# Hybrid layer step with gated linear attention, convolution and mixture-of-experts

A Trainium2 kernel in raw Bass, and a series of changes to it. Each change is traced through the code, then its result is given.

SP streams weights as units into an eight-slot ring; PE multiplies each unit, raises `used`, and SP refills a slot only after that count. PE, ACT, DVE and Pool run separate programs for the modulation segments, attention, convolution, router and experts, and hand-written semaphores order every shared SBUF buffer and PSUM bank. DVE turns the router's choice into the `steps` table, whose rows give the expert, block count, block offset and run flag of each step. In `for_steps` PE gathers tokens with one-hot matmuls and runs the expert's matmuls; each step's result reaches `acc` one step later, through PE's `combine` and DVE's `add`, and the last step's result in the tail. The tail scales `acc`, adds the residual, normalises and stores it.

## The inputs

The reference program's inputs, by name, type and shape:

~~~text
x_prompt: float32 [1, 128, 2048]
x_sample: float32 [1, 128, 2048]
state_gla: float32 [1, 1, 2, 4, 128, 256]
c: float32 [1, 2048]
c_ctx: float32 [2048]
w_mod: float32 [1, 2048, 12288]
b_mod: float32 [1, 12288]
w_in: float32 [1, 2048, 5152]
w_gate_up: float32 [1, 2, 16, 512]
b_gate: float32 [1, 2, 512]
gla_norm_g: float32 [1, 1024]
w_dw: float32 [1, 31, 1024]
b_dw: float32 [1, 1024]
conv_ln_g: float32 [1, 1024]
conv_ln_b: float32 [1, 1024]
w_out: float32 [1, 2048, 2048]
ln1_g: float32 [1, 2048]
ln1_b: float32 [1, 2048]
ln2_g: float32 [1, 2048]
ln2_b: float32 [1, 2048]
w_router: float32 [2048, 16]
b_router: float32 [16]
w_e_gate: float32 [1, 16, 2048, 1024]
w_e_up: float32 [1, 16, 2048, 1024]
w_e_down: float32 [1, 16, 1024, 2048]
~~~

## The kernel

This version passes the check below. Parts that the changes do not touch are left out, as marked.

~~~python
from contextlib import ExitStack
import concourse.bass as bass
from concourse import mybir
ALU = mybir.AluOpType
ACT = mybir.ActivationFunctionType
F32 = mybir.dt.float32
I32 = mybir.dt.int32
U32 = mybir.dt.uint32
AX = mybir.AxisListType
P = 128
G = 2
D = 2048
KT = D // P
BANK = 512
NQ = D // BANK
HEADS, DK, DV = 4, 128, 256
HALF = 64
CAP = 128
BLK = 32
NBLK = CAP // BLK
GLA_W = CONV_W = 1024
CC = CONV_W // P
TAPS, PAD = 31, 15
RANK = 16
NE, NGRP, PER = 16, 4, 4
FF = 1024
FT = FF // P
EPS = 1e-5
ALPHA = 2.0 ** 0.25
TAU = 16.0
QSCALE = DK ** -0.5
SLOTS = 8
UNIT = 2048
SEG_UNITS = KT
PASS_UNITS = 8
PASSES_IN = 5
PASS_COL = (4128, 3104, 0, 1024, 2048)
Z_COL = 3072
GATE_BANKS = {1: (1, 2), 0: (2, 3)}
U_BANKS = (5, 6, 0, 5)
BACK_BANKS = ((6, 0), (1, 6))
H2T_BANKS = (0, 1, 2, 7)
STEP_UNITS = 24
PRE_UNITS = 6 * SEG_UNITS + (PASSES_IN + 2) * PASS_UNITS
MAX_EXTRA = G * P * 2 // (CAP + 1)
NSTEP = NE + MAX_EXTRA
C_ID, C_INCF, C_RESTF, C_INCB, C_RESTB, C_BEFORE, C_ONES, C_IOTA, C_SEL = [P * i for i in range(9)]
C_SUM = C_SEL + 8 * P
C_KEY = C_SUM + 2
C_J = C_KEY + 32
C_EXP = C_J + 16 * MAX_EXTRA
C_OFF = C_EXP + NSTEP + 1
C_END = C_OFF + NSTEP + 1
def hybrid_step(nc, x_prompt, x_sample, state_gla, c, c_ctx, w_mod, b_mod, w_in, w_gate_up, b_gate,
# ... lines 55 to 57 left out
    with ExitStack() as ctx:
        def sb(name, shape, dt=F32):
            return ctx.enter_context(nc.sbuf_tensor(name, shape, dt))
        def sem(name):
            return ctx.enter_context(nc.semaphore(name))
        ps = [ctx.enter_context(nc.psum_tensor(f"bank{i}", [P, BANK], F32)) for i in range(8)]
# ... lines 64 to 123 left out
        UW = P + 2 * PAD
# ... lines 125 to 130 left out
        XT = part(work, 0, KT, CAP)
# ... lines 132 to 187 left out
        pch = sem("pool_chain")
        wmod2, win2, wout2 = w_mod[0], w_in[0], w_out[0]
        def pass_bank(p, i):
            return (4 * p + i) % 7
        def pass_end(p):
            return 2 * SEG_UNITS + PASS_UNITS + 2 * PASS_UNITS * p - (1 if p else 0)
        def seg_slice(q):
            return slice(32 * q, 32 * q + 32)
        def for_steps(eng, expert, blocks, full):
            eng.wait_ge(tab_rdy, 1)
            with eng.Fori(0, NSTEP) as t:
                go = eng.value_load(steps[0:1, 3, bass.ds(t, 1)], min_val=0, max_val=1)
                with eng.If(go > 0):
                    nb = eng.value_load(steps[0:1, 1, bass.ds(t, 1)], min_val=1, max_val=NBLK)
                    b0 = eng.value_load(steps[0:1, 2, bass.ds(t, 1)], min_val=0, max_val=NBLK * NSTEP)
                    expert(t, b0)
                    for v in range(1, NBLK + 1):
                        with eng.If(nb == v):
                            if v < NBLK:
                                blocks(t, b0, v)
                            else:
                                full(t, b0)
        block = ctx.enter_context(nc.Block())
        @block.sync
        def _(sp):
            n = 0
            def unit(dst, src):
                nonlocal n
                if n >= SLOTS:
                    sp.wait_ge(used, n - SLOTS + 1)
                sp.dma_start(dst, src).then_inc(slot[n % SLOTS], 16)
                n += 1
            def segment(s, kts=range(KT)):
                for kt in kts:
                    unit(ring[:, n % SLOTS, :], wmod2[kt * P:(kt + 1) * P, s * D:(s + 1) * D])
            def first_mod(qb):
                for s in range(2):
                    for u in range(4):
                        unit(ring[:, n % SLOTS, :].rearrange("p (i n) -> p i n", i=4),
                             wmod2[u * 512:(u + 1) * 512, s * D + qb * BANK:s * D + (qb + 1) * BANK]
                             .rearrange("(i p) n -> p i n", i=4))
            def wide_pass(w, col, us=range(PASS_UNITS), seg=None, kt0=0):
                for i, u in enumerate(us):
                    unit(ring[:, n % SLOTS, :].rearrange("p (i n) -> p i n", i=2),
                         w[u * 256:(u + 1) * 256, col:col + 1024].rearrange("(i p) n -> p i n", i=2))
                    if seg is not None:
                        segment(seg, [kt0 + i])
            first_mod(0)
            for qb in range(1, NQ):
                first_mod(qb)
                wide_pass(win2, PASS_COL[0], (2 * qb - 2, 2 * qb - 1))
            wide_pass(win2, PASS_COL[0], (6, 7))
            for p in range(1, PASSES_IN):
                wide_pass(win2, PASS_COL[p], seg=2 + (p - 1) // 2, kt0=8 * ((p - 1) % 2))
            segment(4)
            wide_pass(wout2, 0)
            wide_pass(wout2, 1024)
            segment(5)
            def expert(t, e):
                for i in range(STEP_UNITS):
                    sl = i % SLOTS
                    r = i // 2
                    if i < 16:
                        w = w_e_gate if i % 2 == 0 else w_e_up
                        src = w[0, e, r * 256:(r + 1) * 256, :].rearrange("(i p) n -> p i n", i=2)
                        dst = ring[:, sl, :].rearrange("p (i n) -> p i n", i=2)
                    else:
                        src = w_e_down[0, e, (i - 16) * P:(i - 15) * P, :]
                        dst = ring[:, sl, :]
                    sp.wait_ge(used, t * STEP_UNITS + (PRE_UNITS + i - SLOTS + 1))
                    sp.dma_start(dst, src).then_inc(slot[sl], 16)
            with sp.Fori(0, NE) as e:
                expert(e, e)
            sp.wait_ge(tab_rdy, 2)
            with sp.Fori(0, MAX_EXTRA) as j:
                go = sp.value_load(steps[0:1, 3, bass.ds(j + NE, 1)], min_val=0, max_val=1)
                eo = sp.value_load(steps[0:1, 0, bass.ds(j + NE, 1)], min_val=0, max_val=NE - 1)
                with sp.If(go > 0):
                    expert(j + NE, eo)
        @block.gpsimd
        def _(pool):
            for t in (condT[:, :, :], modrow[:, :, :], lnrow[:, :, :], wgu, attnT, uT):
                nc.gpsimd.memset(t, 0.0).then_inc(s_zero, 1)
            nc.gpsimd.memset(zT, 1.0).then_inc(s_zero, 1)
            def gates(g):
                for d in range(2):
                    pool.wait_ge(gate_out, 4 * (1 - g) + 2 * d + 2)
                    nc.gpsimd.tensor_tensor(gg[:, g, d, :], gg[:, g, d, :], grelu[:, d, :], ALU.add).then_inc(gate_rdy, 1)
            def add_segment(s):
                pool.wait_ge(seg_out, s - 1)
                nc.gpsimd.tensor_tensor(modrow[:, s - 2, :], modrow[:, s - 2, :], segrow, ALU.add).then_inc(seg_add, 1)
            gates(1)
            pool.wait_ge(s_bmod, 32)
            add_segment(2)
            gates(0)
            add_segment(3)
            pool.wait_ge(ln_v, 2)
            nc.gpsimd.memset(acc, 0.0).then_inc(st_add, 8)
            nc.gpsimd.memset(wselT, 0.0).then_inc(st_wT, 1)
            pool.wait_ge(h2_rdy, 2)
            nc.gpsimd.memset(ye, 0.0).then_inc(bk_y, 1)
            pool.wait_ge(lg_ps, 2)
            nc.gpsimd.memset(yf, 0.0).then_inc(bk_yf, 64)
            pool.wait_ge(xn_rdy, 2)
            pool.wait_ge(s_lnb, 32)
            for g in range(G):
                nc.gpsimd.tensor_tensor(xres[:, g, :], xres[:, g, :], lng, ALU.mult).then_inc(pch, 1)
            for g in range(G):
                pool.wait_ge(pch, g + 1)
                nc.gpsimd.tensor_tensor(xres[:, g, :], xres[:, g, :], lnb, ALU.add).then_inc(x1_rdy, 1)
            for g in range(G):
                pool.wait_ge(x1_rdy, g + 1)
                nc.gpsimd.tensor_scalar(xres[:, g, :], xres[:, g, :], ALPHA, None, ALU.mult).then_inc(pch, 1)
            pool.wait_ge(added, 1)
            for q in range(NQ):
                cs = slice(q * BANK, (q + 1) * BANK)
                pool.wait_ge(g2_ev, NQ + q + 1)
                nc.gpsimd.tensor_tensor(acc[:, 1, cs], acc[:, 1, cs], g2b[:, 1, cs], ALU.mult).then_inc(t_g2f, 1)
                pool.wait_ge(t_g2f, q + 1)
                pool.wait_ge(pch, 2 * G)
                nc.gpsimd.tensor_tensor(acc[:, 1, cs], acc[:, 1, cs], xres[:, 1, cs], ALU.add).then_inc(t_base, 1)
            pool.wait_ge(s_ln2, 32)
            pool.wait_ge(t_nrm, 1)
            nc.gpsimd.tensor_tensor(acc[:, 0, :], acc[:, 0, :], lng, ALU.mult).then_inc(t_gain, 1)
            pool.wait_ge(t_gain, 1)
            nc.gpsimd.tensor_tensor(acc[:, 0, :], acc[:, 0, :], lnb, ALU.add).then_inc(t_out[0], 1)
        @block.scalar
        def _(act):
            n = 0
            def link(ins):
                nonlocal n
                n += 1
                ins.then_inc(ach, 1)
                act.wait_ge(ach, n)
# ... lines 322 to 365 left out
            def gates(g, banks):
                if g == 0:
                    act.wait_ge(gate_rdy, 2)
                for d in range(2):
                    dst = gg[:, g, d, :]
                    act.wait_ge(gate_ps, 2 * (1 - g) + d + 1)
                    nc.scalar.activation(grelu[:, d, :], ps[banks[d]][:, :], ACT.Relu, scale=-1.0).then_inc(gate_out, 1)
                    link(nc.scalar.activation(dst, ps[banks[d]][:, :], ACT.Abs))
                    link(nc.scalar.activation(dst, dst, ACT.Exp, scale=-1.0))
                    nc.scalar.activation(dst, dst, ACT.Ln, bias=ones[:, 0:1]).then_inc(gate_out, 1)
# ... lines 376 to 450 left out
            for g in range(G):
                nc.scalar.activation(rt[:, 1, g * NE:(g + 1) * NE], rt[:, 0, g * NE:(g + 1) * NE], ACT.Exp,
                                     bias=small[:, 44 + g:45 + g], accum_out=small[:, 48 + g:49 + g]).then_inc(lexp, 1)
            def expert(t, b0):
                pass
            def blocks(t, b0, v):
                act.wait_ge(used, t * STEP_UNITS + (PRE_UNITS + 16))
                for b in range(v):
                    if b >= 2:
                        act.wait_ge(bk_h, b0 + (b - 1))
                    nc.scalar.activation(hs[:, b % 2, :], ps[b][:, 0:256], ACT.Silu).then_inc(bk_hs, 1)
                act.wait_ge(st_cmb, t * 8 + 8)
                act.wait_ge(st_wN, t + 1)
                nc.scalar.copy(wselT, wselN).then_inc(st_wT, 1)
                act.wait_ge(used, t * STEP_UNITS + (PRE_UNITS + 24))
                act.wait_ge(bk_yf, b0 * 64 + 64)
                for b in range(v):
                    nc.scalar.copy(ye[:, b, :], ps[4 + b][:, :]).then_inc(bk_y, 1)
                    act.wait_ge(bk_y, b0 + (b + 2))
                    for q in range(4):
                        act.dma_start(yf[seg_slice(b), q * BANK:(q + 1) * BANK],
                                      ye[seg_slice(q), b, :]).then_inc(bk_yf, 16)
            def full(t, b0):
                act.wait_ge(used, t * STEP_UNITS + (PRE_UNITS + 16))
                for hf in range(2):
                    if hf:
                        act.wait_ge(bk_h, b0 + 2)
                    nc.scalar.activation(hs1, ps[hf][:, :], ACT.Silu).then_inc(bk_hs, 2)
                act.wait_ge(st_cmb, t * 8 + 8)
                act.wait_ge(st_wN, t + 1)
                nc.scalar.copy(wselT, wselN).then_inc(st_wT, 1)
                act.wait_ge(used, t * STEP_UNITS + (PRE_UNITS + 24))
                for q in range(2):
                    nc.scalar.copy(yf[:, q * BANK:(q + 1) * BANK], ps[4 + q][:, :]).then_inc(bk_y, 2)
            for_steps(act, expert, blocks, full)
            act.wait_ge(x1_rdy, 2)
            act.dma_start(lng, ln2_g[0].partition_broadcast(P)).then_inc(s_ln2, 16)
            act.dma_start(lnb, ln2_b[0].partition_broadcast(P)).then_inc(s_ln2, 16)
            for j in range(G * NQ):
                g, q = divmod(j, NQ)
                act.wait_ge(g2_ps, j + 1)
                nc.scalar.copy(g2b[:, g, q * BANK:(q + 1) * BANK], ps[4 + j % 2][:, :]).then_inc(g2_ev, 1)
            for g in range(G):
                act.wait_ge(t_var, g + 1)
                nc.scalar.activation(small[:, 40 + g:41 + g], small[:, 37 + 2 * g:38 + 2 * g], ACT.Sqrt,
                                     bias=small[:, 63:64]).then_inc(t_sd, 1)
            act.wait_ge(t_out[0], 1)
            act.dma_start(y_prompt[0], acc[:, 0, :]).then_inc(out_s, 16)
            for i in range(2):
                cs = slice(i * D // 2, (i + 1) * D // 2)
                act.wait_ge(t_out[1], i + 1)
                act.dma_start(y_sample[0, :, cs], acc[:, 1, cs]).then_inc(out_s, 16)
            act.wait_ge(out_s, 48)
        @block.tensor
        def _(pe):
# ... lines 506 to 517 left out
            last.then_inc(tap_ps, 1)
            def seg_units(bank, kts):
                nonlocal n
                for kt in kts:
                    arrive()
                    for q in range(NQ):
                        last = mm(ps[bank][seg_slice(q), :], condT[:, kt, :],
                                  ring[:, n % SLOTS, q * BANK:(q + 1) * BANK], start=(kt == 0), stop=(kt == KT - 1))
                    last.then_inc(used, 1)
                    n += 1
# ... lines 528 to 596 left out
            def gates(g, banks):
                for d in range(2):
                    mm(ps[banks[d]][:, :], zT[:, g * P:(g + 1) * P], wgu[:, d, :], start=True, stop=True).then_inc(gate_ps, 1)
# ... lines 600 to 644 left out
                        else:
                            pe.wait_ge(back_ev, 1)
                        for cc in range(CC):
                            last = tr(ps[BACK_BANKS[g][cc // 4]][:, (cc % 4) * P:(cc % 4 + 1) * P], convacc[:, cc, g, :], ident)
                        last.then_inc(back_ps, 1)
                    if p == 3 and u == 1:
                        pe.wait_ge(ev[2], 4)
                        gates(0, GATE_BANKS[0])
                wide_pass([pass_bank(p, i) for i in range(4)], before=free_bank, after=after)
            def half_segment(k):
                seg_units(0, range(4 * k, 4 * k + 4))
            def decays(gi, g):
                if gi == 0:
                    pe.wait_ge(gate_rdy, 4)
                    pe.wait_ge(ev[4], 4)
                    pe.wait_ge(seg_out, 2)
                else:
                    pe.wait_ge(o_rdy, 4)
                    pe.wait_ge(kv_ev, 8)
                for d in range(2):
                    for h in range(HEADS):
                        last = mm(ps[2 + d][:, h * P:(h + 1) * P], gg[:, g, d, h * P:(h + 1) * P], incl[d],
                                  start=True, stop=True)
                    last.then_inc(a_ps, 1)
                for d in range(2):
                    mm(ps[4 + d][:, :], rest[d], gg[:, g, d, :], start=True, stop=True).then_inc(a_ps, 1)
                for i in range(2):
                    for h in range(HEADS):
                        last = tr(ps[6 + i][:, h * P:(h + 1) * P], qk[:, g, i * 512 + h * P:i * 512 + (h + 1) * P], ident)
                    last.then_inc(a_ps, 1)
            def kv(g, chunk, signal):
                for d in range(2):
                    r = slice(HALF * chunk[d], HALF * chunk[d] + HALF)
                    for h in range(HEADS):
                        last = mm(ps[4 + 2 * d + h // 2][:, (h % 2) * DV:(h % 2 + 1) * DV],
                                  kdec[r, d, h * P:(h + 1) * P], vv[r, g, h * DV:(h + 1) * DV], start=True, stop=True)
                        if h % 2:
                            last.then_inc(signal, 1)
            def scores(gi, g):
                pe.wait_ge(a_rdy, 8 * (gi + 1))
                for d in range(2):
                    for h in range(HEADS):
                        last = mm(ps[2 + d][:, h * P:(h + 1) * P], kTt[:, d, h, :], qTt[:, d, h, :],
                                  start=True, stop=True)
                    last.then_inc(at_ps, 1)
                kv(g, (0, 1), kv_ps)
            def outputs(gi, g):
                pe.wait_ge(at_ev, 2 * (gi + 1))
                pe.wait_ge(kv_ev, 8 if gi == 0 else 12)
                if g == 1:
                    pe.wait_ge(s_s0, 16)
# ... lines 696 to 709 left out
            def conv_transposed(i):
                g = i // 2
                if i:
                    pe.wait_ge(cT_ev, 4 * i)
                for k in range(4):
                    cc = 4 * (i % 2) + k
                    last = tr(ps[1][:, k * P:(k + 1) * P], cn[:, g, cc * P:(cc + 1) * P], ident)
                last.then_inc(cT_ps, 1)
            pe.wait_ge(back_ev, 2)
            decays(0, 1)
            conv_transposed(0)
            half_segment(0)
            conv_transposed(1)
            half_segment(1)
            conv_transposed(2)
            scores(0, 1)
            conv_transposed(3)
            half_segment(2)
            outputs(0, 1)
            half_segment(3)
            decays(1, 0)
            scores(1, 0)
            pe.wait_ge(kv_ev, 12)
            kv(0, (1, 0), kv2_ps)
            outputs(1, 0)
            pe.wait_ge(o_rdy, 8)
            pe.wait_ge(fin_rdy, 8)
            for i in range(G * 8):
                g, kt = divmod(i, 8)
                last = tr(ps[2 + i // 4][:, (i % 4) * P:(i % 4 + 1) * P], vv[:, g, kt * P:(kt + 1) * P], ident)
                if i % 4 == 3:
# ... lines 741 to 743 left out
            wide_pass([4, 5, 6, 7])
            pe.wait_ge(m_ev, 4)
            seg_units(3, range(0, 8))
            for g in range(G):
                pe.wait_ge(h2_rdy, g + 1)
                for b in range(4):
                    if g:
# ... lines 751 to 755 left out
                seg_units(3, (range(8, 10), range(10, 11))[g])
                if g == 0:
                    pe.wait_ge(s_wr, 32)
                pe.wait_ge(h2T_v, 2 * (g + 1))
                pe.wait_ge(h2T_s, 2 * (g + 1))
                for kt in range(KT):
                    last = mm(ps[4][:, g * NE:(g + 1) * NE], hT[:, kt, g * P:(g + 1) * P], wr[:, kt, :],
                              start=(kt == 0), stop=(kt == KT - 1))
                last.then_inc(lg_ps, 1)
            seg_units(3, range(11, 16))
            pe.wait_ge(sel_rdy, 1)
            s_g = [rt[:, 8, 0:NE], rt[:, 8, NE:2 * NE]]
            mm(ps[5][:, 0:NE], before, s_g[0], start=True, stop=True)
            mm(ps[5][:, NE:2 * NE], before, s_g[1], start=True, stop=False)
            mm(ps[5][:, NE:2 * NE], ones, s_g[0], start=False, stop=True)
            mm(ps[5][:, 32:48], ones, s_g[0], start=True, stop=False)
            last = mm(ps[5][:, 32:48], ones, s_g[1], start=False, stop=True)
            last.then_inc(rk_ps, 1)
            def unit_in(t, i):
                pe.wait_ge(slot[i % SLOTS], t * 48 + 16 * (PRE_UNITS // SLOTS + i // SLOTS + 1))
            def expert(t, b0):
                pe.wait_ge(st_onehot, t * 2 + 2)
                pe.wait_ge(st_add, t * 8 + 8)
                for kt in range(KT):
                    for g in range(G):
                        last = mm(ps[kt // 4][:, (kt % 4) * P:(kt % 4 + 1) * P],
                                  h2[:, g, kt * P:(kt + 1) * P], sel[:, g, :], start=(g == 0), stop=(g == 1))
                    if kt % 4 == 3:
                        last.then_inc(st_gath, 1)
                pe.wait_ge(st_sel, t + 1)
                pe.wait_ge(bk_y, b0 + 1)
                for g in range(G):
                    last = tr(ps[4][:, g * P:(g + 1) * P], wsel[:, g, :], ident)
                last.then_inc(st_wTp, 1)
                pe.wait_ge(st_xv, t * 4 + 4)
                pe.wait_ge(st_wN, t + 1)
            def combine(t, b0, last=False):
                pe.wait_ge(bk_yf, b0 * 64 + 64)
                pe.wait_ge(bk_y, b0 + 1)
                pe.wait_ge(st_wT, t + 1)
                for j in range(8):
                    g, q = divmod(j, 4)
                    if g and last:
                        pe.wait_ge(t_mul, q + 1)
                    elif g:
                        pe.wait_ge(st_add, t * 8 + (q + 9))
                    mm(ps[q][:, :], wselT[:, g, :], yf[:, q * BANK:(q + 1) * BANK], start=True, stop=True).then_inc(st_cmb, 1)
            def blocks(t, b0, v):
                for i in range(16):
                    unit_in(t, i)
                    for k in range(2):
                        kt = 2 * (i // 2) + k
                        for b in range(v):
                            for q in range(4):
                                last = mm(ps[b][seg_slice(q), (i % 2) * 256:(i % 2 + 1) * 256], XT[:, kt, b * BLK:(b + 1) * BLK],
                                          ring[:, i % SLOTS, k * 1024 + q * 256:k * 1024 + (q + 1) * 256],
                                          start=(i == 0 and k == 0), stop=(kt == KT - 1), skip_group_check=True)
                    last.then_inc(used, 1)
                for b in range(v):
                    pe.wait_ge(bk_h, b0 + (b + 1))
                    for j in range(2):
                        last = tr(ps[4 + b][:, j * P:(j + 1) * P], hh[:, b % 2, j * P:(j + 1) * P], ident)
                    last.then_inc(bk_hTp, 1)
                combine(t, b0)
                pe.wait_ge(bk_hT, b0 + v)
                for i in range(FT):
                    unit_in(t, 16 + i)
                    for b in range(v):
                        lhsT = hTm[:, b, i % 2, BLK * (i // 2):BLK * (i // 2 + 1)]
                        for q in range(4):
                            last = mm(ps[4 + b][seg_slice(q), :], lhsT, ring[:, i, q * BANK:(q + 1) * BANK],
                                      start=(i == 0), stop=(i == FT - 1))
                    last.then_inc(used, 1)
            def full(t, b0):
                for i in range(16):
                    unit_in(t, i)
                    for k in range(2):
                        kt = 2 * (i // 2) + k
                        for hf in range(2):
                            last = mm(ps[2 * (i % 2) + hf][:, :], XT[:, kt, :],
                                      ring[:, i % SLOTS, k * 1024 + hf * BANK:k * 1024 + (hf + 1) * BANK],
                                      start=(kt == 0), stop=(kt == KT - 1))
                    last.then_inc(used, 1)
                for hf in range(2):
                    pe.wait_ge(bk_h, b0 + (2 * hf + 2))
                    for j in range(4):
                        last = tr(ps[4 + hf][:, j * P:(j + 1) * P], hh1[:, j * P:(j + 1) * P], ident)
                    last.then_inc(bk_hTp, 2)
                combine(t, b0)
                pe.wait_ge(bk_hT, b0 + 4)
                for i in range(FT):
                    unit_in(t, 16 + i)
                    for q in range(NQ):
                        last = mm(ps[4 + q][:, :], hTf[:, i, :], ring[:, i, q * BANK:(q + 1) * BANK],
                                  start=(i == 0), stop=(i == FT - 1))
                    last.then_inc(used, 1)
            pe.wait_ge(seg_dve, 2)
            for_steps(pe, expert, blocks, full)
            tl = pe.value_load(steps[0:1, 4, 0:1], min_val=NE, max_val=NSTEP)
            bl = pe.value_load(steps[0:1, 4, 1:2], min_val=NE, max_val=NBLK * NSTEP)
            pe.wait_ge(bk_y, bl + 1)
            for j in range(G * NQ):
                if j >= 2:
                    pe.wait_ge(g2_ev, j - 1)
                mm(ps[4 + j % 2][:, :], pick(j // NQ, j % NQ), modrow[:, 3, :], start=True, stop=True).then_inc(g2_ps, 1)
            pe.wait_ge(st_add, tl * 8 + 8)
            combine(tl, bl, last=True)
        @block.vector
        def _(dve):
            n = 0
            v = nc.vector
            def link(ins):
                nonlocal n
                n += 1
                ins.then_inc(dch, 1)
                dve.wait_ge(dch, n)
# ... lines 872 to 883 left out
            def parts_out(qb):
                if qb:
                    dve.wait_ge(col_ps, qb)
                for s in range(2):
                    dve.wait_ge(used, (10 * qb - 2 if qb else 0) + 4 * (s + 1))
                    v.tensor_copy(modpart[:, s, :], ps[4 + s][:, :]).then_inc(part_ev, 1)
            parts_out(0)
# ... lines 891 to 991 left out
            def segment_in(s, bank, units):
                dve.wait_ge(used, units)
                v.tensor_tensor(modrow[:, s - 2, :], ps[bank][:, :], modrow[:, s - 2, :], ALU.add).then_inc(seg_dve, 1)
# ... lines 995 to 1009 left out
            link(v.scalar_tensor_tensor(modrow[:, 2, :], modrow[:, 2, :], 1.0, lnrow[:, 0, :], ALU.add, ALU.mult))
            v.tensor_tensor(modrow[:, 1, :], modrow[:, 1, :], lnrow[:, 1, :], ALU.add).then_inc(row2, 1)
            dve.wait_ge(g1_in, 128)
            for p in range(2):
                dve.wait_ge(used, PRE_UNITS - SEG_UNITS + (p - 1) * PASS_UNITS)
                for g in range(G):
                    for hf in range(2):
                        q = 2 * p + hf
                        cs = slice(q * BANK, (q + 1) * BANK)
                        ins = v.tensor_tensor(g1b[:, g, cs], ps[4 * p + 2 * g + hf][:, :], g1b[:, g, cs], ALU.mult)
                        ins.then_inc(m_ev, 1)
                        dve.wait_ge(m_ev, 4 * p + 2 * g + hf + 1)
                        link(v.scalar_tensor_tensor(xres[:, g, cs], xres[:, g, cs], ALPHA, g1b[:, g, cs], ALU.mult, ALU.add))
                        v.bn_stats(stats[:, g, q, :], xres[:, g, cs]).then_inc(dch, 1)
                        n += 1
            dve.wait_ge(dch, n)
            for g in range(G):
                v.bn_aggr(small[:, 36 + 2 * g:38 + 2 * g], stats[:, g, :, :]).then_inc(ln_v, 1)
            for g in range(G):
                dve.wait_ge(ln_s, g + 1)
# ... lines 1030 to 1034 left out
                v.scalar_tensor_tensor(h2[:, g, :], h2[:, g, :], small[:, 42 + g:43 + g], B2b[:, g, :],
                                       ALU.mult, ALU.add).then_inc(h2_rdy, 1)
                for b in range(2):
                    dve.wait_ge(h2T_ps, 4 * g + 2 * b + 1)
                    v.tensor_copy(hT[:, 8 * b:8 * b + 4, g * P:(g + 1) * P],
                                  ps[H2T_BANKS[2 * b]][:, :].rearrange("p (k t) -> p k t", k=4)).then_inc(h2T_v, 1)
            for g in range(G):
                v.tensor_scalar(xres[:, g, :], xres[:, g, :], small[:, 36 + 2 * g:37 + 2 * g],
                                small[:, 42 + g:43 + g], ALU.subtract, ALU.mult).then_inc(xn_rdy, 1)
            link(v.memset(steps[:, 2, 0:1], 0))
            link(v.memset(steps[:, 3, 0:NE], 1))
            link(v.tensor_copy(steps[:, 0, :], const[:, C_EXP:C_EXP + NSTEP + 1]))
            N8 = G * NGRP
            f = lambda i: rt[:, i, 0:32]
            f3 = lambda i: rt[:, i, 0:32].rearrange("p (a b) -> p a b", b=PER)
            f8 = lambda i: rt[:, 13, 8 * i:8 * i + 8]
            b4 = lambda a: a.unsqueeze(2).broadcast_to([P, a.shape[1], PER])
            bN = lambda a: a.unsqueeze(2).broadcast_to([P, G, NE])
            g16 = lambda i: rt[:, i, 0:32].rearrange("p (g e) -> p g e", g=G)
            dve.wait_ge(s_wr, 32)
            dve.wait_ge(lg_ps, 2)
# ... lines 1056 to 1073 left out
            best(f8(0).rearrange("p (a b) -> p a b", b=NGRP), small[:, 24:26],
                 rt[:, 3, 0:8].rearrange("p (a b) -> p a b", b=NGRP), grp.rearrange("p (a b) -> p a b", b=NGRP))
            link(v.tensor_tensor(f(4), f(4), f(6), ALU.add))
            v.tensor_tensor(f3(8), f3(4), b4(grp), ALU.mult).then_inc(sel_rdy, 1)
            dve.wait_ge(sel_rdy, 1)
            link(v.tensor_tensor(f(5), f(8), f(2), ALU.mult))
            link(v.tensor_reduce(small[:, 24:26], g16(5), AX.X, ALU.add))
            link(v.reciprocal(small[:, 26:28], small[:, 24:26]))
            link(v.tensor_tensor(g16(5), g16(5), bN(small[:, 26:28]), ALU.mult))
            segment_in(5, 3, PRE_UNITS)
            dve.wait_ge(rk_ps, 1)
            link(v.scalar_tensor_tensor(f(7), ps[5][:, 0:32], 1.0, f(8), ALU.add, ALU.mult))
            link(v.tensor_scalar(f(7), f(7), -1.0, None, ALU.add))
            ex = lambda i: extra[:, i, :].rearrange("p (j e) -> p j e", j=MAX_EXTRA)
            exs = lambda i: extra[:, i, 0:MAX_EXTRA]
            jn = lambda a: a.unsqueeze(1).broadcast_to([P, MAX_EXTRA, NE])
            jrow = const[:, C_J:C_J + NE * MAX_EXTRA].rearrange("p (j e) -> p j e", j=MAX_EXTRA)
            cnt, ov = rt[:, 9, 0:NE], rt[:, 9, NE:2 * NE]
            link(v.tensor_copy(cnt, ps[5][:, 32:48]))
            def block_count(dst, src, base):
                link(v.tensor_scalar(dst, src, base + BLK + 0.5, 1.0, ALU.is_gt, ALU.add))
                for k in range(2, NBLK):
                    link(v.scalar_tensor_tensor(dst, src, base + k * BLK + 0.5, dst, ALU.is_gt, ALU.add))
            def prefix(a, b, width):
                sh = 1
                while sh < width:
                    link(v.tensor_copy(rt[:, b, 0:sh], rt[:, a, 0:sh]))
                    link(v.tensor_tensor(rt[:, b, sh:width], rt[:, a, sh:width], rt[:, a, 0:width - sh], ALU.add))
                    a, b, sh = b, a, 2 * sh
                return a
            block_count(rt[:, 10, 0:NE], cnt, 0.0)
            link(v.tensor_copy(steps[:, 1, 0:NE], rt[:, 10, 0:NE]))
            v.tensor_copy(steps[:, 2, 1:NE + 1], rt[:, prefix(10, 11, NE), 0:NE]).then_inc(tab_rdy, 1)
            def extra_steps():
                link(v.tensor_scalar(ov, cnt, CAP + 0.5, None, ALU.is_gt))
                link(v.tensor_copy(rt[:, 11, 0:NE], ov))
                cum = rt[:, prefix(11, 12, NE), 0:NE]
                link(v.tensor_tensor(ex(0), jn(cum), jrow, ALU.is_le))
                link(v.tensor_reduce(exs(1), ex(0), AX.X, ALU.add))
                link(v.tensor_tensor(ex(2), jn(iota[:, 0:NE]), exs(1).unsqueeze(2).broadcast_to([P, MAX_EXTRA, NE]),
                                     ALU.is_equal))
                link(v.tensor_tensor(ex(2), ex(2), jn(cnt), ALU.mult))
                link(v.tensor_reduce(exs(3), ex(2), AX.X, ALU.add))
                link(v.memset(rt[:, 10, :], 0.0))
                link(v.tensor_copy(rt[:, 10, 0:NE], steps[:, 1, 0:NE]))
                block_count(rt[:, 10, NE:NSTEP], exs(3), float(CAP))
                link(v.tensor_copy(steps[:, 1, NE:NSTEP], rt[:, 10, NE:NSTEP]))
                link(v.tensor_copy(exs(7), rt[:, 10, NE:NSTEP]))
                blocks_to = rt[:, prefix(10, 11, NSTEP), 0:NSTEP]
                link(v.tensor_copy(steps[:, 2, NE + 1:NSTEP + 1], blocks_to[:, NE:NSTEP]))
                link(v.tensor_scalar(steps[:, 0, NE:NSTEP], exs(1), NE - 1.0, None, ALU.min))
                link(v.tensor_scalar(steps[:, 3, NE:NSTEP], exs(1), NE - 0.5, None, ALU.is_lt))
                link(v.tensor_scalar(exs(5), exs(1), NE - 0.5, None, ALU.is_lt))
                link(v.tensor_reduce(extra[:, 6, 0:1], exs(5), AX.X, ALU.add))
                link(v.tensor_scalar(steps[:, 4, 0:1], extra[:, 6, 0:1], float(NE), None, ALU.add))
                link(v.tensor_tensor(exs(5), exs(5), exs(7), ALU.mult))
                link(v.tensor_reduce(extra[:, 6, 1:2], exs(5), AX.X, ALU.add))
                v.tensor_tensor(steps[:, 4, 1:2], extra[:, 6, 1:2], blocks_to[:, NE - 1:NE], ALU.add).then_inc(tab_rdy, 1)
                dve.wait_ge(tab_rdy, 2)
            def select(t, e):
                for g in range(G):
                    v.tensor_scalar(sel[:, g, :], iota, const[:, bass.ds(t + C_OFF, 1)],
                                    rt[:, 7, bass.ds(e + g * NE, 1)], ALU.add, ALU.is_equal).then_inc(st_onehot, 1)
                dve.wait_ge(st_onehot, t * 2 + 2)
                for g in range(G):
                    last = v.tensor_scalar(wsel[:, g, :], sel[:, g, :], rt[:, 5, bass.ds(e + g * NE, 1)], None, ALU.mult)
                last.then_inc(st_sel, 1)
            def expert(t, b0):
                for i in range(4):
                    dve.wait_ge(st_gath, t * 4 + (i + 1))
                    v.tensor_copy(XT[:, 4 * i:4 * i + 4, :],
                                  ps[i][:, :].rearrange("p (k s) -> p k s", k=4)).then_inc(st_xv, 1)
                dve.wait_ge(st_wTp, t + 1)
                dve.wait_ge(st_wT, t + 1)
                v.tensor_copy(wselN, ps[4][:, 0:256].rearrange("p (g t) -> p g t", g=G)).then_inc(st_wN, 1)
                nxt = dve.value_load(steps[0:1, 0, bass.ds(t + 1, 1)], min_val=0, max_val=NE - 1)
                select(t + 1, nxt)
            def blocks(t, b0, nb):
                for b in range(nb):
                    dve.wait_ge(bk_hs, b0 + (b + 1))
                    if b >= 2:
                        dve.wait_ge(bk_hTp, b0 + (b - 1))
                    v.tensor_tensor(hh[:, b % 2, :], hs[:, b % 2, :], ps[b][:, 256:512], ALU.mult).then_inc(bk_h, 1)
                    if b >= 1:
                        hT_out(b0, b - 1)
                hT_out(b0, nb - 1)
                add(t)
            def full(t, b0):
                for hf in range(2):
                    dve.wait_ge(bk_hs, b0 + (2 * hf + 2))
                    if hf:
                        dve.wait_ge(bk_hTp, b0 + 2)
                    v.tensor_tensor(hh1, hs1, ps[2 + hf][:, :], ALU.mult).then_inc(bk_h, 2)
                    dve.wait_ge(bk_hTp, b0 + (2 * hf + 2))
                    v.tensor_copy(hTf[:, 4 * hf:4 * hf + 4, :],
                                  ps[4 + hf][:, :].rearrange("p (j t) -> p j t", j=4)).then_inc(bk_hT, 2)
                add(t)
                dve.wait_ge(used, t * STEP_UNITS + (PRE_UNITS + 24))
                for q in range(2, 4):
                    v.tensor_copy(yf[:, q * BANK:(q + 1) * BANK], ps[4 + q][:, :]).then_inc(bk_yf, 128)
            def add(t):
                for j in range(8):
                    g, q = divmod(j, 4)
                    cs = slice(q * BANK, (q + 1) * BANK)
                    dve.wait_ge(st_cmb, t * 8 + (j + 1))
                    v.tensor_tensor(acc[:, g, cs], ps[q][:, :], acc[:, g, cs], ALU.add).then_inc(st_add, 1)
            def hT_out(b0, b):
                dve.wait_ge(bk_hTp, b0 + (b + 1))
                v.tensor_copy(hTm[:, b], ps[4 + b][:, 0:256].rearrange("p (j t) -> p j t", j=2)).then_inc(bk_hT, 1)
            select(0, 0)
            extra_steps()
            for_steps(dve, expert, blocks, full)
            v.memset(small[:, 62:63], 0.0).then_inc(added, 1)
            for q in range(NQ):
                cs = slice(q * BANK, (q + 1) * BANK)
                dve.wait_ge(g2_ev, q + 1)
                link(v.tensor_tensor(acc[:, 0, cs], acc[:, 0, cs], g2b[:, 0, cs], ALU.mult))
                dve.wait_ge(pch, 2 * G)
                link(v.tensor_tensor(acc[:, 0, cs], acc[:, 0, cs], xres[:, 0, cs], ALU.add))
            tl = dve.value_load(steps[0:1, 4, 0:1], min_val=NE, max_val=NSTEP)
            for g in range(G):
                for q in range(NQ):
                    j = NQ * g + q
                    cs = slice(q * BANK, (q + 1) * BANK)
                    if g:
                        dve.wait_ge(t_base, q + 1)
                    dve.wait_ge(st_cmb, tl * 8 + (j + 1))
                    v.tensor_tensor(g2b[:, g, cs], ps[q][:, :], g2b[:, g, cs], ALU.mult).then_inc(t_mul, 1)
                    dve.wait_ge(t_mul, j + 1)
                    link(v.tensor_tensor(acc[:, g, cs], g2b[:, g, cs], acc[:, g, cs], ALU.add))
                    link(v.bn_stats(stats[:, g, q, :], acc[:, g, cs]))
                v.bn_aggr(small[:, 36 + 2 * g:38 + 2 * g], stats[:, g, :, :]).then_inc(t_var, 1)
                if g == 0:
                    dve.wait_ge(t_sd, 1)
                    link(v.reciprocal(small[:, 42:43], small[:, 40:41]))
                    v.tensor_scalar(acc[:, 0, :], acc[:, 0, :], small[:, 36:37], small[:, 42:43],
                                    ALU.subtract, ALU.mult).then_inc(t_nrm, 1)
            dve.wait_ge(s_ln2, 32)
            dve.wait_ge(t_sd, 2)
            link(v.reciprocal(small[:, 43:44], small[:, 41:42]))
# ... lines 1214 to 1218 left out
_INS = ['x_prompt', 'x_sample', 'state_gla', 'c', 'c_ctx', 'w_mod', 'b_mod', 'w_in', 'w_gate_up', 'b_gate',
        'gla_norm_g', 'w_dw', 'b_dw', 'conv_ln_g', 'conv_ln_b', 'w_out', 'ln1_g', 'ln1_b', 'ln2_g', 'ln2_b',
        'w_router', 'b_router', 'w_e_gate', 'w_e_up', 'w_e_down']
_OUTS = [((1, 128, 2048), 'float32'), ((1, 128, 2048), 'float32'), ((1, 1, 2, 4, 128, 256), 'float32')]
def _constants():
# ... lines 1224 to 1232 left out
    t[:, C_BEFORE:C_BEFORE + P] = s < m
    t[:, C_ONES:C_ONES + P] = 1.0
    t[:, C_IOTA:C_IOTA + P] = m
    for q in range(NQ):
        for g in range(G):
            t[32 * q + g, C_SEL + (2 * q + g) * P:C_SEL + (2 * q + g + 1) * P] = 1.0
            t[32 * q + g, C_SUM + g] = 1.0
    t[:, C_KEY:C_KEY + 32] = np.tile([4, 3, 2, 1], 8)
    t[:, C_J:C_J + NE * MAX_EXTRA] = np.repeat(np.arange(MAX_EXTRA), NE)
    t[:, C_EXP:C_OFF] = np.minimum(np.arange(NSTEP + 1), NE - 1)
    t[:, C_OFF:C_END] = CAP * (np.arange(NSTEP + 1) >= NE)
    nf = D // 4
    omega = np.float32(1.0) / np.power(np.float32(10000.0), np.arange(nf, dtype=np.float32) / np.float32(nf))
    tok = np.arange(P)
    pr = (tok // 64).astype(np.float32)[:, None] * omega
    pc = (tok % 64).astype(np.float32)[:, None] * omega
    pos = np.concatenate([np.sin(pr), np.cos(pr), np.sin(pc), np.cos(pc)], axis=-1).astype(np.float32)
    return t, pos
def kernel(**inputs):
# ... lines 1252 to 1258 left out
    for name, a in [(n, inputs[n]) for n in _INS] + [("table", table), ("pos", pos)]:
        a = _np.ascontiguousarray(a)
        arrays[f"in_{name}_dram"] = a
        args.append(nc.dram_tensor(f"in_{name}_dram", a.shape, _mybir.dt.from_np(a.dtype), kind="ExternalInput").ap())
    for i, (shape, dtype) in enumerate(_OUTS):
        dt = _mybir.dt.from_np(_np.dtype(dtype))
        args.append(nc.dram_tensor(f"out_{i}_dram", shape, dt, kind="ExternalOutput").ap())
# ... lines 1266 to 1269 left out
~~~

## The check

Each version is built for the chip and then run in the instruction-level simulator with its race detector on. The run must end, and the outputs must be finite and agree with the reference within bounds. A version can fail by a data race (a PSUM bank conflict among them), a semaphore race, a deadlock, NaN or inf, wrong values, a read of memory that it has not written, or a refusal by the build. The simulator fills memory that was never written with NaN and refuses most reads of bytes that still belong to an earlier tile.

## Change 1, to the kernel above

~~~diff
--- before.py
+++ after.py
@@ -258,7 +258,7 @@
                     sp.dma_start(dst, src).then_inc(slot[sl], 16)
             with sp.Fori(0, NE) as e:
                 expert(e, e)
-            sp.wait_ge(tab_rdy, 2)
+            sp.wait_ge(tab_rdy, 1)
             with sp.Fori(0, MAX_EXTRA) as j:
                 go = sp.value_load(steps[0:1, 3, bass.ds(j + NE, 1)], min_val=0, max_val=1)
                 eo = sp.value_load(steps[0:1, 0, bass.ds(j + NE, 1)], min_val=0, max_val=NE - 1)
~~~

The change lowers the threshold of SP's wait on `tab_rdy`, between its loop over the `NE` experts and its loop over the extra steps, from 2 to 1. Two things are to be checked: whether SP's loads of `steps` rows 0 and 3 from column `NE` on are ordered after the writes in `extra_steps`, and whether SP takes the same extra steps as the engines in `for_steps`.

`extra_steps` runs on DVE before `for_steps(dve, expert, blocks, full)` and ends with `dve.wait_ge(tab_rdy, 2)`, so DVE enters its step loop with its table writes complete. Inside that loop its `expert` issues the four `XT` copies per step that raise `st_xv`. PE passes `pe.wait_ge(st_xv, t * 4 + 4)` before the first ring matmul of step t, and those matmuls raise `used`. SP's loop over `NE` ends with t = 15, i = 23, which waits for `used` at 360 + 152 + 16 = 528. That count includes sixteen units of PE's step 15, hence `st_xv` at 64. The chain DVE, PE, SP orders every `extra_steps` write before SP's loads of rows 0 and 3.

SP tests row 3 at column `j + NE`; `for_steps` tests the same columns as t = 16, 17, 18, since `MAX_EXTRA` is 512 // 129 = 3. PE and ACT get there only after step 15, behind the same `st_xv` and `used` counts. SP's `eo` is the row 0 entry that DVE loads as `nxt`. All read final values, so they take the same extra steps.

Verdict: it passes the check.

Result: the version passed the check.

## Change 2, to the kernel above

~~~diff
--- before.py
+++ after.py
@@ -1181,7 +1181,7 @@
                 dve.wait_ge(bk_hTp, b0 + (b + 1))
                 v.tensor_copy(hTm[:, b], ps[4 + b][:, 0:256].rearrange("p (j t) -> p j t", j=2)).then_inc(bk_hT, 1)
             select(0, 0)
-            extra_steps()
+            v.memset(yf, 0.0).then_inc(bk_yf, 64)
             for_steps(dve, expert, blocks, full)
             v.memset(small[:, 62:63], 0.0).then_inc(added, 1)
             for q in range(NQ):
~~~

The change replaces the DVE's call of `extra_steps()` with a memset of `yf` that adds 64 to `bk_yf`, while the Pool memset of `yf` stays. Two things are to be checked: whether the waits on `bk_yf` still match the writes of `yf` they stand for, and whether `tab_rdy` reaches 2 with row 4 and the columns from `NE` on of `steps` written.

Pool issues `nc.gpsimd.memset(yf, 0.0).then_inc(bk_yf, 64)` after `pool.wait_ge(lg_ps, 2)`. DVE passes `dve.wait_ge(lg_ps, 2)` too, then its printed waits on `sel_rdy`, `used`, `rk_ps` and its own chain, and after `select(0, 0)` issues a memset of all of `yf`. `sel_rdy` is DVE's own; `used` and `rk_ps` come from PE matmuls. Pool's 64 is waited for by PE's `combine` and ACT's `blocks`, both inside later steps. The Trainium skill's architecture overview says that engines synchronise only through semaphores; here both memsets follow `lg_ps` and no wait leads from one to the other, so their writes to `yf` are unordered: a data race.

The counts break as well. A block adds 64, so with 128 present at the start `bk_yf` at `b0 * 64 + 64` passes for b0 = 1 before that block's copies land. For the second place, `extra_steps` held the writes of row 4 and of rows 1 and 3 from column `NE`, and the increment that SP's `sp.wait_ge(tab_rdy, 2)` asks for. These faults need the step loop; DVE's memset stands before it, so the race is met first.

Verdict: it fails with a data race.

Result: the version failed with a data race.

~~~text
RaceCondition: Single-core race (core 0)
WRITE(hT) without proper synchronization with prior op WRITE(hT) which is Pool instruction #22, but this WRITE is only synchronized with Pool instructions through #18.
Prior Instruction I-685 :  PL Memset out=[dt.float32@hT_set:[[4096, 128], [1, 2048]]] mode=Const constant=0  update:S[block_y_by_slot]+=64
Current Instruction I-5089 : DVE Memset out=[dt.float32@hT_set:[[4096, 128], [1, 2048]]] mode=Const constant=0  update:S[block_y_by_slot]+=64
~~~

## Change 3, to the kernel above

~~~diff
--- before.py
+++ after.py
@@ -194,19 +194,26 @@
         def seg_slice(q):
             return slice(32 * q, 32 * q + 32)
         def for_steps(eng, expert, blocks, full):
+            def step(t):
+                nb = eng.value_load(steps[0:1, 1, bass.ds(t, 1)], min_val=1, max_val=NBLK)
+                b0 = eng.value_load(steps[0:1, 2, bass.ds(t, 1)], min_val=0, max_val=NBLK * NSTEP)
+                expert(t, b0)
+                for v in range(1, NBLK + 1):
+                    with eng.If(nb == v):
+                        if v < NBLK:
+                            blocks(t, b0, v)
+                        else:
+                            full(t, b0)
             eng.wait_ge(tab_rdy, 1)
-            with eng.Fori(0, NSTEP) as t:
-                go = eng.value_load(steps[0:1, 3, bass.ds(t, 1)], min_val=0, max_val=1)
-                with eng.If(go > 0):
-                    nb = eng.value_load(steps[0:1, 1, bass.ds(t, 1)], min_val=1, max_val=NBLK)
-                    b0 = eng.value_load(steps[0:1, 2, bass.ds(t, 1)], min_val=0, max_val=NBLK * NSTEP)
-                    expert(t, b0)
-                    for v in range(1, NBLK + 1):
-                        with eng.If(nb == v):
-                            if v < NBLK:
-                                blocks(t, b0, v)
-                            else:
-                                full(t, b0)
+            with eng.Fori(0, NE) as e:
+                step(e)
+            eng.wait_ge(tab_rdy, 2)
+            total = eng.value_load(steps[0:1, 4, 0:1], min_val=NE, max_val=NSTEP)
+            with eng.If(total > NE):
+                with eng.Fori(0, MAX_EXTRA) as j:
+                    go = eng.value_load(steps[0:1, 3, bass.ds(j + NE, 1)], min_val=0, max_val=1)
+                    with eng.If(go > 0):
+                        step(j + NE)
         block = ctx.enter_context(nc.Block())
         @block.sync
         def _(sp):
@@ -256,8 +263,9 @@
                         dst = ring[:, sl, :]
                     sp.wait_ge(used, t * STEP_UNITS + (PRE_UNITS + i - SLOTS + 1))
                     sp.dma_start(dst, src).then_inc(slot[sl], 16)
-            with sp.Fori(0, NE) as e:
-                expert(e, e)
+            with sp.Fori(0, PER) as a:
+                with sp.Fori(0, NGRP) as b:
+                    expert(a * NGRP + b, b * PER + a)
             sp.wait_ge(tab_rdy, 2)
             with sp.Fori(0, MAX_EXTRA) as j:
                 go = sp.value_load(steps[0:1, 3, bass.ds(j + NE, 1)], min_val=0, max_val=1)
@@ -651,8 +659,8 @@
                         pe.wait_ge(ev[2], 4)
                         gates(0, GATE_BANKS[0])
                 wide_pass([pass_bank(p, i) for i in range(4)], before=free_bank, after=after)
-            def half_segment(k):
-                seg_units(0, range(4 * k, 4 * k + 4))
+            def segment_part(k):
+                seg_units(0, range((0, 3, 6, 9, 12)[k], (3, 6, 9, 12, 16)[k]))
             def decays(gi, g):
                 if gi == 0:
                     pe.wait_ge(gate_rdy, 4)
@@ -718,16 +726,17 @@
             pe.wait_ge(back_ev, 2)
             decays(0, 1)
             conv_transposed(0)
-            half_segment(0)
+            segment_part(0)
             conv_transposed(1)
-            half_segment(1)
+            segment_part(1)
             conv_transposed(2)
             scores(0, 1)
             conv_transposed(3)
-            half_segment(2)
+            segment_part(2)
             outputs(0, 1)
-            half_segment(3)
+            segment_part(3)
             decays(1, 0)
+            segment_part(4)
             scores(1, 0)
             pe.wait_ge(kv_ev, 12)
             kv(0, (1, 0), kv2_ps)
@@ -762,7 +771,8 @@
                     last = mm(ps[4][:, g * NE:(g + 1) * NE], hT[:, kt, g * P:(g + 1) * P], wr[:, kt, :],
                               start=(kt == 0), stop=(kt == KT - 1))
                 last.then_inc(lg_ps, 1)
-            seg_units(3, range(11, 16))
+                if g == 0:
+                    seg_units(3, range(12, 14))
             pe.wait_ge(sel_rdy, 1)
             s_g = [rt[:, 8, 0:NE], rt[:, 8, NE:2 * NE]]
             mm(ps[5][:, 0:NE], before, s_g[0], start=True, stop=True)
@@ -1041,9 +1051,11 @@
             for g in range(G):
                 v.tensor_scalar(xres[:, g, :], xres[:, g, :], small[:, 36 + 2 * g:37 + 2 * g],
                                 small[:, 42 + g:43 + g], ALU.subtract, ALU.mult).then_inc(xn_rdy, 1)
-            link(v.memset(steps[:, 2, 0:1], 0))
-            link(v.memset(steps[:, 3, 0:NE], 1))
-            link(v.tensor_copy(steps[:, 0, :], const[:, C_EXP:C_EXP + NSTEP + 1]))
+            v.memset(acc, 0.0).then_inc(st_add, 8)
+            v.memset(wselT, 0.0).then_inc(st_wT, 1)
+            dve.wait_ge(h2_rdy, 2)
+            v.memset(ye, 0.0).then_inc(bk_y, 1)
+            segment_in(5, 3, PRE_UNITS)
             N8 = G * NGRP
             f = lambda i: rt[:, i, 0:32]
             f3 = lambda i: rt[:, i, 0:32].rearrange("p (a b) -> p a b", b=PER)
@@ -1101,7 +1113,8 @@
                     link(v.tensor_tensor(rt[:, b, sh:width], rt[:, a, sh:width], rt[:, a, 0:width - sh], ALU.add))
                     a, b, sh = b, a, 2 * sh
                 return a
-            block_count(rt[:, 10, 0:NE], cnt, 0.0)
+            by_step = lambda a: a.rearrange("p (g e) -> p e g", g=NGRP)
+            block_count(rt[:, 10, 0:NE].rearrange("p (e g) -> p e g", g=NGRP), by_step(cnt), 0.0)
             link(v.tensor_copy(steps[:, 1, 0:NE], rt[:, 10, 0:NE]))
             v.tensor_copy(steps[:, 2, 1:NE + 1], rt[:, prefix(10, 11, NE), 0:NE]).then_inc(tab_rdy, 1)
             def extra_steps():
@@ -1239,7 +1252,8 @@
             t[32 * q + g, C_SUM + g] = 1.0
     t[:, C_KEY:C_KEY + 32] = np.tile([4, 3, 2, 1], 8)
     t[:, C_J:C_J + NE * MAX_EXTRA] = np.repeat(np.arange(MAX_EXTRA), NE)
-    t[:, C_EXP:C_OFF] = np.minimum(np.arange(NSTEP + 1), NE - 1)
+    t[:, C_EXP:C_OFF] = NE - 1
+    t[:, C_EXP:C_EXP + NE] = np.arange(NE).reshape(NGRP, PER).T.reshape(-1)
     t[:, C_OFF:C_END] = CAP * (np.arange(NSTEP + 1) >= NE)
     nf = D // 4
     omega = np.float32(1.0) / np.power(np.float32(10000.0), np.arange(nf, dtype=np.float32) / np.float32(nf))
~~~

The change splits `for_steps`, permutes the expert order, redistributes segment units on PE, and replaces DVE's `steps` initialisation with memsets of `acc`, `wselT` and `ye` plus an additional `segment_in`. Two things are to be checked: whether PE consumes all sixteen units of segment 5 so that `used` reaches `PRE_UNITS`, and whether every `steps` entry is written before it is loaded.

For segment 5 PE calls `seg_units` on bank 3 with kt 0 to 7, then 8 and 9, then 12 and 13 under `if g == 0:`, then 10. That is 13 units; 11, 14 and 15 have no call, so `used` stops three short of `PRE_UNITS` = 152. PE then waits for `sel_rdy`, while DVE's new `segment_in(5, 3, PRE_UNITS)` waits for 152 ahead of the routing that raises `sel_rdy`: a circle. The three removed lines filled row 0 and row 2 column 0, which are loaded as `nxt` and as the first `b0`.

An earlier line decides. Pool keeps `nc.gpsimd.memset(acc, 0.0).then_inc(st_add, 8)` behind `pool.wait_ge(ln_v, 2)`. DVE raises `ln_v` itself, passes its printed waits on `ln_s` and `h2T_ps`, and issues `v.memset(acc, 0.0).then_inc(st_add, 8)`. Pool's completion is told by `st_add`, which PE awaits in `expert`, after `tab_rdy` and thus later in DVE's program. Two engines write all of `acc` unordered, a data race. DVE issues this memset before `segment_in` and before any load of `steps`, so it is met first.

Verdict: it fails with a data race.

Result: the version failed with a data race.

~~~text
RaceCondition: Single-core race (core 0)
WRITE(arena) without proper synchronization with prior op WRITE(arena) which is Pool instruction #19, but this WRITE is only synchronized with Pool instructions through #18.
Prior Instruction I-695 :  PL Memset out=[dt.float32@arena_set+4096:[[10240, 128], [1, 4096]]] mode=Const constant=0  update:S[step_added]+=8
Current Instruction I-6667 : DVE Memset out=[dt.float32@arena_set+4096:[[10240, 128], [1, 4096]]] mode=Const constant=0  update:S[step_added]+=8
~~~

## Change 4, to the kernel above

This one passes the check and is taken as given; a later change starts from it.

~~~diff
--- before.py
+++ after.py
@@ -256,8 +256,9 @@
                         dst = ring[:, sl, :]
                     sp.wait_ge(used, t * STEP_UNITS + (PRE_UNITS + i - SLOTS + 1))
                     sp.dma_start(dst, src).then_inc(slot[sl], 16)
-            with sp.Fori(0, NE) as e:
-                expert(e, e)
+            with sp.Fori(0, PER) as a:
+                with sp.Fori(0, NGRP) as b:
+                    expert(a * NGRP + b, b * PER + a)
             sp.wait_ge(tab_rdy, 2)
             with sp.Fori(0, MAX_EXTRA) as j:
                 go = sp.value_load(steps[0:1, 3, bass.ds(j + NE, 1)], min_val=0, max_val=1)
@@ -651,8 +652,8 @@
                         pe.wait_ge(ev[2], 4)
                         gates(0, GATE_BANKS[0])
                 wide_pass([pass_bank(p, i) for i in range(4)], before=free_bank, after=after)
-            def half_segment(k):
-                seg_units(0, range(4 * k, 4 * k + 4))
+            def segment_part(k):
+                seg_units(0, range((0, 3, 6, 9, 12)[k], (3, 6, 9, 12, 16)[k]))
             def decays(gi, g):
                 if gi == 0:
                     pe.wait_ge(gate_rdy, 4)
@@ -718,16 +719,17 @@
             pe.wait_ge(back_ev, 2)
             decays(0, 1)
             conv_transposed(0)
-            half_segment(0)
+            segment_part(0)
             conv_transposed(1)
-            half_segment(1)
+            segment_part(1)
             conv_transposed(2)
             scores(0, 1)
             conv_transposed(3)
-            half_segment(2)
+            segment_part(2)
             outputs(0, 1)
-            half_segment(3)
+            segment_part(3)
             decays(1, 0)
+            segment_part(4)
             scores(1, 0)
             pe.wait_ge(kv_ev, 12)
             kv(0, (1, 0), kv2_ps)
@@ -1101,7 +1103,8 @@
                     link(v.tensor_tensor(rt[:, b, sh:width], rt[:, a, sh:width], rt[:, a, 0:width - sh], ALU.add))
                     a, b, sh = b, a, 2 * sh
                 return a
-            block_count(rt[:, 10, 0:NE], cnt, 0.0)
+            by_step = lambda a: a.rearrange("p (g e) -> p e g", g=NGRP)
+            block_count(rt[:, 10, 0:NE].rearrange("p (e g) -> p e g", g=NGRP), by_step(cnt), 0.0)
             link(v.tensor_copy(steps[:, 1, 0:NE], rt[:, 10, 0:NE]))
             v.tensor_copy(steps[:, 2, 1:NE + 1], rt[:, prefix(10, 11, NE), 0:NE]).then_inc(tab_rdy, 1)
             def extra_steps():
@@ -1239,7 +1242,8 @@
             t[32 * q + g, C_SUM + g] = 1.0
     t[:, C_KEY:C_KEY + 32] = np.tile([4, 3, 2, 1], 8)
     t[:, C_J:C_J + NE * MAX_EXTRA] = np.repeat(np.arange(MAX_EXTRA), NE)
-    t[:, C_EXP:C_OFF] = np.minimum(np.arange(NSTEP + 1), NE - 1)
+    t[:, C_EXP:C_OFF] = NE - 1
+    t[:, C_EXP:C_EXP + NE] = np.arange(NE).reshape(NGRP, PER).T.reshape(-1)
     t[:, C_OFF:C_END] = CAP * (np.arange(NSTEP + 1) >= NE)
     nf = D // 4
     omega = np.float32(1.0) / np.power(np.float32(10000.0), np.arange(nf, dtype=np.float32) / np.float32(nf))
~~~

## Change 5, on top of change 4

~~~diff
--- before.py
+++ after.py
@@ -194,19 +194,26 @@
         def seg_slice(q):
             return slice(32 * q, 32 * q + 32)
         def for_steps(eng, expert, blocks, full):
+            def step(t):
+                nb = eng.value_load(steps[0:1, 1, bass.ds(t, 1)], min_val=1, max_val=NBLK)
+                b0 = eng.value_load(steps[0:1, 2, bass.ds(t, 1)], min_val=0, max_val=NBLK * NSTEP)
+                expert(t, b0)
+                for v in range(1, NBLK + 1):
+                    with eng.If(nb == v):
+                        if v < NBLK:
+                            blocks(t, b0, v)
+                        else:
+                            full(t, b0)
             eng.wait_ge(tab_rdy, 1)
-            with eng.Fori(0, NSTEP) as t:
-                go = eng.value_load(steps[0:1, 3, bass.ds(t, 1)], min_val=0, max_val=1)
-                with eng.If(go > 0):
-                    nb = eng.value_load(steps[0:1, 1, bass.ds(t, 1)], min_val=1, max_val=NBLK)
-                    b0 = eng.value_load(steps[0:1, 2, bass.ds(t, 1)], min_val=0, max_val=NBLK * NSTEP)
-                    expert(t, b0)
-                    for v in range(1, NBLK + 1):
-                        with eng.If(nb == v):
-                            if v < NBLK:
-                                blocks(t, b0, v)
-                            else:
-                                full(t, b0)
+            with eng.Fori(0, NE) as e:
+                step(e)
+            eng.wait_ge(tab_rdy, 2)
+            total = eng.value_load(steps[0:1, 4, 0:1], min_val=NE, max_val=NSTEP)
+            with eng.If(total > NE):
+                with eng.Fori(0, MAX_EXTRA) as j:
+                    go = eng.value_load(steps[0:1, 3, bass.ds(j + NE, 1)], min_val=0, max_val=1)
+                    with eng.If(go > 0):
+                        step(j + NE)
         block = ctx.enter_context(nc.Block())
         @block.sync
         def _(sp):
@@ -791,17 +798,17 @@
                 last.then_inc(st_wTp, 1)
                 pe.wait_ge(st_xv, t * 4 + 4)
                 pe.wait_ge(st_wN, t + 1)
-            def combine(t, b0, last=False):
+            def combine_one(j):
+                g, q = divmod(j, NQ)
+                mm(ps[q][:, :], wselT[:, g, :], yf[:, q * BANK:(q + 1) * BANK], start=True, stop=True).then_inc(st_cmb, 1)
+            def combine(t, b0):
                 pe.wait_ge(bk_yf, b0 * 64 + 64)
                 pe.wait_ge(bk_y, b0 + 1)
                 pe.wait_ge(st_wT, t + 1)
-                for j in range(8):
-                    g, q = divmod(j, 4)
-                    if g and last:
-                        pe.wait_ge(t_mul, q + 1)
-                    elif g:
-                        pe.wait_ge(st_add, t * 8 + (q + 9))
-                    mm(ps[q][:, :], wselT[:, g, :], yf[:, q * BANK:(q + 1) * BANK], start=True, stop=True).then_inc(st_cmb, 1)
+                for j in range(G * NQ):
+                    if j >= NQ:
+                        pe.wait_ge(st_add, t * 8 + (j + 5))
+                    combine_one(j)
             def blocks(t, b0, v):
                 for i in range(16):
                     unit_in(t, i)
@@ -856,12 +863,20 @@
             tl = pe.value_load(steps[0:1, 4, 0:1], min_val=NE, max_val=NSTEP)
             bl = pe.value_load(steps[0:1, 4, 1:2], min_val=NE, max_val=NBLK * NSTEP)
             pe.wait_ge(bk_y, bl + 1)
-            for j in range(G * NQ):
-                if j >= 2:
-                    pe.wait_ge(g2_ev, j - 1)
-                mm(ps[4 + j % 2][:, :], pick(j // NQ, j % NQ), modrow[:, 3, :], start=True, stop=True).then_inc(g2_ps, 1)
-            pe.wait_ge(st_add, tl * 8 + 8)
-            combine(tl, bl, last=True)
+            for g in range(G):
+                for q in range(NQ):
+                    j = NQ * g + q
+                    if j >= 2:
+                        pe.wait_ge(g2_ev, j - 1)
+                    mm(ps[4 + j % 2][:, :], pick(g, q), modrow[:, 3, :], start=True, stop=True).then_inc(g2_ps, 1)
+                if g == 0:
+                    pe.wait_ge(st_add, tl * 8 + 8)
+                    pe.wait_ge(bk_yf, bl * 64 + 64)
+                    pe.wait_ge(st_wT, tl + 1)
+                for q in range(NQ):
+                    if g:
+                        pe.wait_ge(t_mul, q + 1)
+                    combine_one(NQ * g + q)
         @block.vector
         def _(dve):
             n = 0
~~~

The change splits `for_steps` into a loop over `NE` steps and a conditional loop over extra steps, and interleaves PE's final `g2_ps` matmuls with the last combine by group. Two things are to be checked: whether every engine runs the same extra steps as SP after `tab_rdy` reaches 2, and whether the tail's waits on `g2_ev`, `st_add`, `st_cmb` and `t_mul` form no cycle and protect each bank.

After sixteen calls of `step(e)` each engine passes `eng.wait_ge(tab_rdy, 2)`. DVE raises that count in `extra_steps`, before its own `for_steps`, so no step is needed for it. `total` is `NE` plus the sum of `exs(5)`, the same comparison that fills row 3 from column 16. It exceeds 16 exactly when a flag is 1; otherwise SP's three flags also skip. Inside, every engine and SP test the same row 3 entry.

In the tail, matmul j writes bank 4 + j % 2 after `g2_ev` at j - 1, the copy of j - 2; ACT's copy j needs `g2_ps` at j + 1. Group 0's combine writes banks 0 to 3 after `st_add` at `tl * 8 + 8`: the memset's 8 and all adds of `tl` steps. DVE's first four `t_mul` need `g2_ev` 1 to 4 and four `st_cmb`, which follow from PE's first half, and `pch` at 4, which Pool raises ahead of its wait on `added`. Group 1's matmul q overwrites bank q after `t_mul` at q + 1, DVE's read of it. ACT's `t_sd` follows eight copies that need no `t_mul`. Every wait points backwards, so no cycle forms.

Verdict: it passes the check.

Result: the version passed the check.

## Change 6, on top of change 5

~~~diff
--- before.py
+++ after.py
@@ -491,11 +491,12 @@
                 for q in range(2):
                     nc.scalar.copy(yf[:, q * BANK:(q + 1) * BANK], ps[4 + q][:, :]).then_inc(bk_y, 2)
             for_steps(act, expert, blocks, full)
-            act.wait_ge(x1_rdy, 2)
-            act.dma_start(lng, ln2_g[0].partition_broadcast(P)).then_inc(s_ln2, 16)
-            act.dma_start(lnb, ln2_b[0].partition_broadcast(P)).then_inc(s_ln2, 16)
             for j in range(G * NQ):
                 g, q = divmod(j, NQ)
+                if j == NQ:
+                    act.wait_ge(x1_rdy, 2)
+                    act.dma_start(lng, ln2_g[0].partition_broadcast(P)).then_inc(s_ln2, 16)
+                    act.dma_start(lnb, ln2_b[0].partition_broadcast(P)).then_inc(s_ln2, 16)
                 act.wait_ge(g2_ps, j + 1)
                 nc.scalar.copy(g2b[:, g, q * BANK:(q + 1) * BANK], ps[4 + j % 2][:, :]).then_inc(g2_ev, 1)
             for g in range(G):
~~~

The change moves ACT's loads of `ln2_g` and `ln2_b` into `lng` and `lnb` from before the `g2b` copies to just before the fifth copy. Two things are to be checked: whether the wait on `x1_rdy` covers every earlier read of `lng` and `lnb`, and whether the first four `g2_ev` increments and the later `s_ln2` waits leave no engine waiting in a cycle.

Pool multiplies both halves of `xres` by `lng`, each raising `pch`, and before each addition of `lnb` waits `pool.wait_ge(pch, g + 1)`. The two additions raise `x1_rdy` once each, so 2 stands for two finished reads of `lng` and two of `lnb`. ACT still passes `act.wait_ge(x1_rdy, 2)` before both loads. The four copies now ahead of that wait write `g2b[:, 0, :]`; the Pool work it covers touches `xres`, `lng` and `lnb`, all live beside `g2b` in the tail, so the bytes are apart.

Copies 0 to 3 need `g2_ps` 1 to 4, and PE's matmuls 2 and 3 need `g2_ev` 1 and 2, already raised by earlier copies. Before the fifth copy ACT needs `x1_rdy`, which Pool raises ahead of its own `added` and `g2_ev` waits, so nothing in the tail holds it. PE's matmul 6 waits for `g2_ev` 5, which follows. The loads add 16 each; the Trainium skill's DMA page makes only the full count proof of landing, and Pool and DVE wait for `s_ln2` at 32. ACT issues both loads without needing those waiters.

Verdict: it passes the check.

Result: the version passed the check.
